# A change to a kernel

A Trainium2 kernel in raw Bass. Each change is traced through the code before it is run; then its result is given, and at the end why.

## The inputs

From the reference program:

~~~python
D_MODEL = 1024
BATCH = 1
SEQ = 512
DEPTH = 2
M_HEADS = 4
M_HEAD_DIM = 256
M_WIDTH = M_HEADS * M_HEAD_DIM
M_CHUNK = 128
CONV_WIDTH = 5
ATT_SLOTS = 8
ATT_HEAD_DIM = 64
ATT_PATTERNS = ((128, 1), (512, 4), (2048, 16))
N_PATTERNS = 3
ATT_HEADS = ATT_SLOTS * N_PATTERNS
ATT_WIDTH = ATT_HEADS * ATT_HEAD_DIM
ATT_OUT = ATT_SLOTS * ATT_HEAD_DIM
D_FF = -(-8 * D_MODEL // (3 * 256)) * 256
DN_ALPHA = (2 * DEPTH) ** 0.25
DN_BETA = (8 * DEPTH) ** -0.25
LN_EPS = 1e-5
NEG = -1e30
IN_SECTIONS = (2 * M_WIDTH, M_WIDTH, M_WIDTH, 4 * M_HEADS, 3 * ATT_WIDTH, 2 * D_MODEL)
N_IN = sum(IN_SECTIONS)
HEAD_DIM = 64
EPS = 1e-6
LRU_WIDTH = D_MODEL // 2
LRU_BLOCKS = 8
LRU_BLOCK = LRU_WIDTH // LRU_BLOCKS
LRU_CONV = 4
LRU_C = 8.0
SB_HEADS = 8
SB_WIDTH = SB_HEADS * HEAD_DIM
Q_BLOCK = 128
N_EVEN_SPLITS = 5
SWA_HEADS = D_MODEL // HEAD_DIM
SWA_KV_HEADS = 4
SWA_GROUP = SWA_HEADS // SWA_KV_HEADS
WINDOW = 128
D_FF_2 = 2816
FFN_CONV = 3
N_EVEN = (DEPTH + 1) // 2
def setup_inputs(seed=0):
    out = dict(first_inputs(seed))
    for name, value in second_inputs(seed + 1).items():
        if name != "x":
            out[name + "_2"] = value
    return out
def setup_inputs(seed=0):
    import zlib
    import numpy as np
    out = dict(_drawn_inputs(seed))
    spreads = {}
    factors = {'conv_w': 5.983,
     'conv_b': 64.0,
     'gn_w': 8.0,
     'b_ada': 5.513,
     'norm_mix_g_2': 8.0,
     'norm_ffn_g_2': 7.621,
     'ev_conv_b_2': 4.595,
     'ev_ba_2': 8.0,
     'ev_bx_2': 8.0,
     'ev_qn_g_2': 8.0,
     'ev_kn_g_2': 21.799,
     'od_qn_g_2': 24.319,
     'od_kn_g_2': 28.196,
     'od_sinks_2': 64.0,
     'ffn_conv_b_2': 8.0}
    for name, (base, spread) in spreads.items():
        noise = np.random.default_rng([zlib.crc32(name.encode()), seed]).standard_normal(out[name].shape)
        drawn = base * np.exp(spread * noise) if base else spread * noise
        out[name] = __import__('jax').numpy.asarray(drawn.astype(out[name].dtype))
    for name, factor in factors.items():
        out[name] = (out[name] * factor).astype(out[name].dtype)
    return out
~~~

## The kernel

This version passes the check below. Parts that the changes do not touch are left out, as marked.

~~~python
from contextlib import ExitStack
import numpy as np
import concourse.bass as bass
from concourse import mybir
from concourse.alu_op_type import AluOpType as ALU
F32 = mybir.dt.float32
F32R = mybir.dt.float32r
ACT = mybir.ActivationFunctionType
AX = mybir.AxisListType
S = 512
D = 1024
NT = D // 128
FF = 2816
FT = FF // 128
ALPHA = float(4 ** 0.25)
LN_EPS = 1e-5
# ... lines 17 to 20 left out
NRAW, NSPLIT, AHEAD = 5, 4, 3
CH = 1024
KB = 1024
BASE = 16512
# ... lines 25 to 60 left out
    at, plan = 0, {}
# ... lines 62 to 72 left out
    def rearrange(self, *_, **__):
        return self
# ... lines 75 to 85 left out
class Lane:
    def __init__(self, e, name, sems, count, at):
        self.e, self.name, self.sems, self.count, self.at, self.past = e, name, sems, count, at, {}
# ... lines 89 to 95 left out
    def wait_ge(self, sem, n):
        if n > self.past.get(sem, 0):
            self.past[sem] = n
            self.e.wait_ge(self.sems.get(sem), n)
    def prior(self):
        return self.name, self.count.get(self.name, 0)
    def af(self, o, i, f, *keys, **k):
        return self.e.activation(o, i, f, **k).then_inc(*self.done(*keys))
    def cp(self, o, i, *keys):
        if self.name == "act":
            return self.e.activation(o, i, ACT.Copy).then_inc(*self.done(*keys))
        return self.e.tensor_copy(o, i).then_inc(*self.done(*keys))
    def tt(self, o, a, b, op, *keys):
        return self.e.tensor_tensor(o, a, b, op).then_inc(*self.done(*keys))
    def ts(self, o, a, s1, s2, op0, op1, *keys):
        if s2 is None:
            return self.e.tensor_scalar(o, a, s1, None, op0).then_inc(*self.done(*keys))
        return self.e.tensor_scalar(o, a, s1, s2, op0, op1).then_inc(*self.done(*keys))
    def stt(self, o, a, s, b, op0, op1, *keys):
        return self.e.scalar_tensor_tensor(out=o, in0=a, scalar=s, in1=b, op0=op0, op1=op1).then_inc(*self.done(*keys))
    def recip(self, o, i, *keys):
        return self.e.reciprocal(o, i).then_inc(*self.done(*keys))
    def red(self, o, i, op, *keys, **k):
        return self.e.tensor_reduce(o, i, AX.X, op, **k).then_inc(*self.done(*keys))
# ... lines 120 to 126 left out
    def dma(self, o, i, sem, *keys):
        return self.e.dma_start(o, i).then_inc(*self.done(*keys, sem=sem, by=16))
    def mm(self, o, l, r, start, stop, *keys):
        m = self.e.matmul(o, l, r, start=start, stop=stop)
        return m.then_inc(*self.done(*keys)) if keys else m
# ... lines 132 to 134 left out
def program(nc, A, out, order):
# ... lines 136 to 138 left out
    lin_end = {} if dry else order["lin"]
# ... lines 140 to 142 left out
    def on(name, *key):
        return name, 0 if dry else known[name, key[0] if len(key) == 1 else key]
    def at(name, kb, shape, dt=F32, base=ARENA):
        if dry:
            return Null()
        n = names[name] = names.get(name, 0) + 1
        return nc.alloc_sbuf_tensor_at(f"{name}_{n}", list(shape), dt, offset=base + int(kb * KB))
# ... lines 150 to 153 left out
    his = [at(f"whi{i}", 20 + 4 * i, [128, CH], F32R, BASE) for i in range(NSPLIT)]
    los = [at(f"wlo{i}", 36 + 4 * i, [128, CH], F32R, BASE) for i in range(NSPLIT)]
    H = at("H", 52, [128, NT, S], F32, BASE)
    UH = at("UH", 68, [128, NT, S], F32R, BASE)
    UL = at("UL", 84, [128, NT, S], F32R, BASE)
# ... lines 159 to 164 left out
    AD = at("AD", cb, [128, 4, 48], F32, BASE)
    cb += 0.75
    SM = at("SM", cb, [128, 160], F32, BASE)
# ... lines 168 to 180 left out
    CS = SM[:, 0:16]
# ... lines 182 to 184 left out
    S1, B1, GB = (SM[:, 64 + 8 * i:72 + 8 * i] for i in range(3))
    EPS_LN, EPS_RMS, WARM = SM[:, 104:105], SM[:, 105:106], SM[:, 106:107]
    DN = SM[:, 120:128]
    def vec(name, i, j, n=1):
        a = plan[(name, i)][0] + j
        return VT[:, a:a + n]
    def ad(blk, j, t=0, n=8):
        return AD[:, blk, 8 * j + t:8 * j + t + n]
    PS = [Null()] * 8 if dry else [nc.psum_tensor(f"ps{i}", [128, 512], F32).__enter__() for i in range(8)]
    bank_out, turn = {}, {}
    LIN, LIN4, AUX, ADA = (0, 1), (0, 1, 2, 3), (4, 5, 6), (7,)
    def bank(p, group, key, *emptied_by):
        b = group[turn.get(group, 0) % len(group)]
        turn[group] = turn.get(group, 0) + 1
        for name, k in bank_out.get(b, ()):
            p.wait_ge(*on(name, k))
        bank_out[b] = emptied_by
        bank_of[key] = b
        return PS[b]
    def ps(key):
        return PS[bank_of.get(key, 0)]
    fed = {"pe": 0, "act": 0, "pool": 0, "fill": 0, "dfill": 0}
    def take(spec):
        i = fed["pe"]
        fed["pe"] += 1
        if dry:
            chunks.append(spec)
        assert chunks[i] == spec, (i, chunks[i], spec)
        return i
    rank = {}
    def split_slot(i):
        while len(rank) <= i:
            n = len(rank)
            rank[n] = 0 if n == 0 else rank[n - 1] + (1 if chunks[n - 1][0] else 0)
        return rank[i] % NSPLIT
    def landed(i):
        return f"w{i % NRAW}", 16 * (i // NRAW + 1)
    def sp_load(s, i):
        split, name, lay, k0, kn, c0, cw = chunks[i]
        if i >= NRAW:
            if chunks[i - NRAW][0]:
                s.wait_ge(*on("pool", "lo", i - NRAW))
            else:
                s.wait_ge(*on("dve", "acd", i - NRAW))
        src = A[name][lay][k0 * 128:(k0 + kn) * 128, c0:c0 + cw].rearrange("(t p) n -> p t n", p=128)
# ... lines 230 to 232 left out
    def act_split(a, upto):
        while fed["act"] < min(upto, len(chunks)):
            i = fed["act"]
            fed["act"] += 1
            if not chunks[i][0]:
                continue
            q, n = split_slot(i), chunks[i][4] * chunks[i][6]
            a.wait_ge(*landed(i))
            if q in free_after:
                a.wait_ge(*on("pe", "used", free_after[q]))
            free_after[q] = i
            a.cp(his[q][:, 0:n], raws[i % NRAW][:, 0:n], ("hi", i))
    def pool_split(g, upto):
        while fed["pool"] < min(upto, len(chunks)):
            i = fed["pool"]
            fed["pool"] += 1
            if not chunks[i][0]:
                continue
            q, n = split_slot(i), chunks[i][4] * chunks[i][6]
            g.wait_ge(*on("act", "hi", i))
            g.tt(los[q][:, 0:n], raws[i % NRAW][:, 0:n], his[q][:, 0:n].bitcast(F32), ALU.subtract, ("lo", i))
    def soon(*key):
        return lin_end[key] + 1 + AHEAD
    def pe_lin(p, jobs, KT, XH, XL, xw=None, group=LIN):
        banks = [bank(p, group, key, ev) for key, _, _, _, ev in jobs]
        for k0 in range(0, KT, 8):
            kn = min(8, KT - k0)
            cs = [take((True, name, lay, k0, kn, c0, 128)) for _, name, lay, c0, _ in jobs]
            for kt in range(kn):
                k = k0 + kt
                for job, i, o in zip(jobs, cs, banks):
                    q = split_slot(i)
                    wh, wl = (x[q][:, kt * 128:(kt + 1) * 128] for x in (his, los))
                    if kt == 0:
                        p.wait_ge(*on("act", "hi", i))
                    if xw:
                        p.wait_ge(*xw(k)[0])
                    p.mm(o[:, :], wh, XH[:, k, :], k == 0, False)
                    if kt == 0:
                        p.wait_ge(*on("pool", "lo", i))
                    p.mm(o[:, :], wl, XH[:, k, :], False, False)
                    if xw:
                        p.wait_ge(*xw(k)[1])
                    if kt < kn - 1:
                        p.mm(o[:, :], wh, XL[:, k, :], False, False)
                    else:
                        p.mm(o[:, :], wh, XL[:, k, :], False, k == KT - 1, ("used", i), job[0])
                        lin_end[job[0]] = i
    def pe_rows(p, key, name, lay, c0, blocks, group, emptied_by, XH, XL, xw, between=None):
        banks = [bank(p, group, key + (i,), emptied_by[i]) for i in range(len(blocks))]
        for k0 in range(0, NT, 2):
            i = take((True, name, lay, k0, 2, c0, 512))
            q = split_slot(i)
            p.wait_ge(*on("act", "hi", i))
            for kt in range(2):
                k = k0 + kt
                wh, wl = (x[q][:, kt * 512:(kt + 1) * 512] for x in (his, los))
                if xw:
                    p.wait_ge(*xw(k)[0])
                    p.wait_ge(*xw(k)[1])
                for b, ((cols, m), bk) in enumerate(zip(blocks, banks)):
                    o = bk[0:m, :]
                    p.mm(o, XH[:, k, cols], wh, k == 0, False)
                    if kt == 0 and b == 0:
                        p.wait_ge(*on("pool", "lo", i))
                    p.mm(o, XH[:, k, cols], wl, False, False)
                    end = kt == 1 and b == len(blocks) - 1
                    ks = ([("used", i)] if end else []) + ([key + (b,)] if k == NT - 1 else [])
                    p.mm(o, XL[:, k, cols], wh, False, k == NT - 1, *ks)
# ... lines 302 to 314 stand in the diff
            return
        p.wait_ge(*on("dve", "acc", u))
        o = bank(p, ADA, ("adr", u), ("dve", ("ad", u)))
# ... lines 318 to 333 stand in the diff
                w = raws[i % NRAW][:, kt * 512:(kt + 1) * 512]
                k = CS[:, 8 * (blk // 2) + 2 * n + kt:8 * (blk // 2) + 2 * n + kt + 1]
                ks = [("acd", i)] if kt else []
                if n + kt == 0:
                    v.ts(ACC[:, :], w, k, None, ALU.mult, None)
                else:
                    v.wait_ge(*v.prior())
                    v.stt(ACC[:, :], w, k, ACC[:, :], ALU.mult, ALU.add, *ks, *([("acc", u)] if n == 3 and kt else []))
            return
        v.wait_ge(*on("pe", "adr", u))
        if blk > 1:
            v.wait_ge(*on("dve", "vt", "all"))
        v.tt(AD[:, blk, 4 * q:4 * q + 4], ps(("adr", u))[:, 0:4],
             vec("b_ada" if blk < 2 else "ada_b_2", blk % 2, 4 * q, 4), ALU.add, ("ad", u))
    def wait_ada(v, blk, *js):
        for j in js:
            v.wait_ge(*on("dve", "ad", 12 * blk + 2 * j + 1))
# ... lines 351 to 356 stand in the diff
            for i in range(n):
                a, _ = plan[(name, i)]
                if nr == 1:
                    for x in range(2):
                        s.dma(rows[a % 128:a % 128 + 1, a // 128, 64 * x:64 * x + 64], A[name], sem, "all")
                    continue
                if name in ("c", "c_2", "ev_ba_2", "ev_bx_2", "ev_lam_2"):
                    src = A[name].rearrange("a (r p) -> (a r) p", p=128)
                elif name in ("conv_w", "ffn_conv_w_2", "ev_conv_w_2"):
                    src = A[name][i].rearrange("a (r p) -> (a r) p", p=128)
                else:
                    src = A[name][i].rearrange("(r p) -> r p", p=128)
                r = 0
                while r < nr:
                    t, q = divmod(a + r, 128)
                    m = min(nr - r, 128 - q)
                    s.dma(rows[q:q + m, t, :], src[r:r + m, :], sem, "all")
                    r += m
    def sp_program(s):
# ... lines 376 to 384 stand in the diff
                    s.dma(BG[:, j:j + 1], A["b_gates"][j].rearrange("(a b) -> a b", b=1), "misc", "all")
# ... lines 386 to 400 stand in the diff
                     *([("xt", kt)] if b == 3 else []))
    def dve_start(v):
        v.memset(EPS_LN, LN_EPS)
# ... lines 404 to 463 stand in the diff
            n = min(4, ngrp - t0)
            o = bank(p, AUX, ("vt", t0), ("dve", ("vt", t0)))
            for t in range(n):
                p.tr(o[:, t * 128:(t + 1) * 128], rows[:, t0 + t, :], ident, *([("vt", t0)] if t == n - 1 else []))
        o = bank(p, AUX, "skb", ("dve", "skb"))
        p.wait_ge(*on("misc", "all"))
        p.mm(o[:, 0:16], CO[0:1, C_ONE:C_ONE + 128], SK, True, True, "skb")
    def dve_vectors(v):
        for t0 in range(1, ngrp, 4):
            n = min(4, ngrp - t0)
            v.wait_ge(*on("pe", "vt", t0))
            v.cp(VT[:, t0 * 128:(t0 + n) * 128], ps(("vt", t0))[:, 0:n * 128], ("vt", t0), ("vt", "all"))
        v.wait_ge(*on("pe", "skb"))
        v.cp(SKB, ps("skb")[:, 0:16], "skb")
        lam = vec("ev_lam_2", 0, 0, 4)
        v.wait_ge(*on("dve", "vt", "all"))
        v.stt(C8, lam, -1.0, lam, ALU.mult, ALU.min, "c8a")
        v.ts(LM, lam, -1.0, 0.0, ALU.mult, ALU.max)
        for i, (vn, sc) in enumerate((("ev_qn_g_2", 0.125), ("ev_kn_g_2", 1.0),
                                      ("od_qn_g_2", 0.125), ("od_kn_g_2", 1.0))):
            v.ts(QG[:, i:i + 1], vec(vn, 0, 0, 1), sc, None, ALU.mult, None, "qg")
# ... lines 485 to 489 left out
    def dve_decay(v):
        v.wait_ge(*on("act", "c8b"))
        v.tt(C8, C8, LM, ALU.add)
        v.wait_ge(*v.prior())
        v.ts(C8, C8, 8.0, None, ALU.mult, None, "c8")
# ... lines 495 to 499 left out
    def lo_lane(nid, kt):
        return "pool" if nid != "n0" and kt in (1, 3, 5) else "dve"
    def xu(nid):
        return lambda k: (on("act", "uh", nid, k), on(lo_lane(nid, k), "ul", nid, k))
    def dve_lo(v, nid, kt, sq):
        if lo_lane(nid, kt) == "dve":
            v.wait_ge(*on("act", "uh", nid, kt))
            v.tt(UL[:, kt, :], sq[kt % 2][:, :], UH[:, kt, :].bitcast(F32), ALU.subtract, ("ul", nid, kt))
    def pool_lo(g, nid):
        sq = norm_tiles(nid)[0]
        for kt in (1, 3, 5):
            g.wait_ge(*on("act", "uh", nid, kt))
            g.tt(UL[:, kt, :], sq[kt % 2][:, :], UH[:, kt, :].bitcast(F32), ALU.subtract, ("ul", nid, kt))
    def pe_norm_ln(p, nid, mod):
        sq = norm_tiles(nid)[0]
        o = bank(p, AUX, ("var", nid), ("act", ("sd", nid)))
        for kt in range(NT):
            p.wait_ge(*on("act", "sqr", nid, kt))
            p.mm(o[:, :], ones, sq[kt % 2][:, :], kt == 0, kt == NT - 1, ("tot", nid, kt))
# ... lines 519 to 523 left out
    def dve_norm_ln(v, nid, rid, g, b, keep, mod, scaled_before):
        sq, R = norm_tiles(nid)
        if scaled_before:
            v.wait_ge(*on("act", "Hs", scaled_before, NT - 1))
# ... lines 528 to 537 left out
        for kt in range(NT):
            v.wait_ge(*on("dve", "H", rid, kt))
# ... lines 540 to 549 left out
        for kt in range(NT + 1):
# ... lines 551 to 559 left out
    def act_norm_ln(a, nid, mod):
        sq, R = norm_tiles(nid)
        for kt in range(NT):
# ... lines 563 to 577 left out
        for kt in range(NT):
            a.wait_ge(*on("dve", "s", nid, kt))
            a.cp(UH[:, kt, :], sq[kt % 2][:, :], ("uh", nid, kt))
    def act_scaled(a, nid, kt, keep):
        a.wait_ge(*on("dve", "gb", nid))
        a.wait_ge(*on("dve", "s", nid, kt))
        a.af(H[:, kt, :], H[:, kt, :], ACT.Identity, ("Hs", nid, kt), scale=keep, bias=GB[:, kt:kt + 1])
    def act_warm(a):
        a.wait_ge(*on("dve", "eps"))
        a.wait_ge(*a.prior())
        a.af(WARM, EPS_LN, ACT.Sqrt)
    def dve_norm_rms(v, nid, g, mod):
        sq, R = norm_tiles(nid)
# ... lines 591 to 598 left out
        for kt in range(NT + 1):
# ... lines 600 to 609 left out
    def act_norm_rms(a, nid, squares):
        sq, R = norm_tiles(nid)
# ... lines 612 to 615 left out
        for kt in range(NT):
# ... lines 617 to 622 left out
    def pe_residual(p, rid, name, lay, KT, XH, XL, xw, sums, emptied_by=None, fill=False):
        sq, part = sum_tiles(rid)
# ... lines 625 to 633 left out
        p.wait_ge(*on("dve", "part", rid, NT - 2))
        p.mm(o[:, :], ones, part[:, :], True, False)
        if sums == "means":
            p.wait_ge(*on("dve", "H", rid, NT - 1))
            p.mm(o[:, :], ones, H[:, NT - 1, :], False, True, ("sum", rid))
        else:
            p.wait_ge(*on("act", "sq", rid, NT - 1))
            p.mm(o[:, :], ones, sq[(NT - 2) % 2][:, :], False, True, ("sum", rid))
    def dve_residual(v, rid, gate, sums, kept, fill=False):
        sq, part = sum_tiles(rid)
        for m in range(NT):
# ... lines 645 to 648 left out
            v.stt(H[:, m, :], ps((rid, m))[:, :], gate[:, m:m + 1], H[:, m, :], ALU.mult, ALU.add, ("H", rid, m))
# ... lines 650 to 652 left out
            elif sums == "squares" and 0 < m < NT - 1:
                v.wait_ge(*v.prior())
                v.wait_ge(*on("act", "sq", rid, m))
                v.tt(part[:, :], part[:, :], sq[(m - 1) % 2][:, :], ALU.add, ("part", rid, m))
    def act_residual(a, rid, sums, chunks_to):
        if sums != "turned":
            act_warm(a)
        sq, part = sum_tiles(rid)
        for m in range(NT):
            act_split(a, chunks_to(m))
            if sums == "squares":
                if m > 2:
                    a.wait_ge(*on("dve", "part", rid, m - 2))
                a.wait_ge(*on("dve", "H", rid, m))
                a.af(part[:, :] if m == 0 else sq[(m - 1) % 2][:, :], H[:, m, :], ACT.Square, ("sq", rid, m))
            elif sums == "turned" and m:
# ... lines 669 to 671 left out
    OT = at("OT", 68, [128, 4, D], F32, BASE)
    stores = {3: (0, 4), 5: (4, 6), 6: (6, 7), 7: (7, 8)}
    def pe_turned(p, rid, kt):
        o = bank(p, AUX, ("ot", kt), ("act", ("ot", kt)))
        p.wait_ge(*on("dve", "H", rid, kt))
        for b in range(4):
            p.tr(o[:, b * 128:(b + 1) * 128], H[:, kt, b * 128:(b + 1) * 128], ident, *([("ot", kt)] if b == 3 else []))
# ... lines 679 to 681 left out
    def sp_store(s):
        dst = out[0].rearrange("(b p) d -> p b d", p=128)
        for kt in stores:
            c = slice(128 * stores[kt][0], 128 * stores[kt][1])
            s.wait_ge(*on("act", "ot", kt))
            s.dma(dst[:, :, c], OT[:, :, c], "out", "all")
        s.wait_ge(*on("out", "all"))
    att = []
    for _ in range(2):
        T = dict(YBH=at("YBH", 0, [128, 4, S], F32R), YBL=at("YBL", 8, [128, 4, S], F32R),
                 NUM=at("NUM", 16, [128, 3, 4, S]), VA=[at(f"VA{i}", 40 + 10 * i, [128, 5, 512]) for i in range(2)],
                 qk=ring("qk", 60, 4, 640), sx=ring("sx", 70, 3, 1024), pt=ring("pt", 82, 2, 1024),
                 ND0=at("ND0", 90, [128, 1024]), RR=at("RR", 70, [8, 3, 2, S]), MI=at("MI", 82, [8, 2, S]))
        att.append(T)
    A_LIN, A_SC, A_TR, A_PV = (0, 1), (2, 3), (4, 5), (6,)
    def v_blocks(g):
        if g:
            return [(slice(q, S, 4), 128) for q in range(4)]
        return ([(slice(0, 64), 64)] + [(slice(64 + 128 * i, 192 + 128 * i), 128) for i in range(3)]
                + [(slice(448, 512), 64)])
    def p_jobs(g):
        if g:
            return [(b, 0, 128, b) for b in range(4)]
        return [(0, 64, 64, 0), (0, 128, 128, 1), (1, 0, 128, 1), (1, 128, 128, 2),
                (2, 0, 128, 2), (2, 128, 128, 3), (3, 0, 128, 3), (3, 128, 64, 4)]
    def qk_tile(P, which):
        g, j = divmod(P, 4)
        return 4112 + 1536 * which + g * 512 + j * 128
    def copy_lane(n, half):
# ... lines 711 to 716 stand in the diff
            bl = v_blocks(g)
            pe_rows(p, ("V", lay, g), "w_in", lay, 4112 + 3072 + g * 512, bl, (0, 1, 2, 3) if g else (0, 1, 2, 3, 4),
                    [(v_lane(i), ("VA", lay, g, i)) for i in range(len(bl))], UH, UL, xw)
# ... lines 720 to 730 stand in the diff
                v_rows(g + 1, None)
            if n < 22:
                qk(n // 2 + 1, n % 2)
            if n < 24:
                W, po, P = 256 if g == 0 else 128, 64 * (n % 2), n // 2
                q, k = T["qk"][2 * (P % 2)], T["qk"][2 * (P % 2) + 1]
                for w in range(2):
                    p.wait_ge(*on("act", "qk", lay, P, w))
                if g == 0:
                    p.wait_ge(*on("pool", "pad", lay))
                nb = 2 if g == 0 else 1
                os = [bank(p, A_SC, ("sc", lay, n, i), ("dve", ("sc", lay, n, i))) for i in range(nb)]
                for b in range(4):
                    c0 = b * W % 512
                    p.mm(os[b * W // 512][:, c0:c0 + W], q[po:po + 64, b * 128:(b + 1) * 128],
                         k[po:po + 64, b * 128:b * 128 + W], True, True,
                         *([("sc", lay, n, b * W // 512)] if (b + 1) * W % 512 == 0 else []))
            if 0 < n < 25:
# ... lines 749 to 753 left out
                for half in range(len(jobs) // 4):
                    o = bank(p, A_TR, ("tr", lay, m, half), (copy_lane(m, half), ("pt", lay, m, half)))
                    for i in range(4):
                        b, c0, w, _ = jobs[4 * half + i]
                        p.tr(o[0:w, i * 128:(i + 1) * 128], sc[:, b * W + c0:b * W + c0 + w], ident,
                             *([("tr", lay, m, half)] if i == 3 else []))
            if n > 1:
# ... lines 761 to 765 left out
                if m % 8 == 0:
                    for i in range(len(v_blocks(gm))):
                        p.wait_ge(*on(v_lane(i), "VA", lay, gm, i))
                if m % 2 == 0:
                    pv = bank(p, A_PV, ("pv", lay, m // 2), ("act", ("NUM", lay, m // 2)))
                po = 64 * (m % 2)
                for i, (b, c0, w, vb) in enumerate(jobs):
                    p.mm(pv[po:po + 64, b * 128:(b + 1) * 128], T["VA"][gm % 2][0:w, vb, hm * 64:(hm + 1) * 64],
                         pt[0:w, i * 128:(i + 1) * 128], gm > 0 or i % 2 == 0, gm > 0 or i % 2 == 1,
                         *([("pv", lay, m)] if i == len(jobs) - 1 else []))
            pe_fill(p)
    def copy_pt(e, lay, m, half):
# ... lines 778 to 785 left out
        elif half == 0:
# ... lines 787 to 791 left out
    def copy_v(e, lay, g):
        for i, (_, m) in enumerate(v_blocks(g)):
            if v_lane(i) == e.name:
                if g == 2:
                    e.wait_ge(*on("pe", "pv", lay, 7))
                e.wait_ge(*on("pe", "V", lay, g, i))
                e.cp(att[lay]["VA"][g % 2][0:m, i, :], ps(("V", lay, g, i))[0:m, :], ("VA", lay, g, i))
    def act_attention(a, lay, scaled):
        T = att[lay]
        def qk(P, which):
            g = P // 4
            act_split(a, soon("qk", lay, P, which))
            t, o = T["qk"][2 * (P % 2) + which], ps(("qk", lay, P, which))
            if P > 1:
                a.wait_ge(*on("pe", "sc", lay, 2 * P - 3, 1 if 2 * P - 3 < 8 else 0))
            a.wait_ge(*on("pe", "qk", lay, P, which))
            if which and g == 0:
                a.cp(t[:, 64:576], o[:, :], ("qk", lay, P, which))
                return
            src = o[:, :] if g == 0 else o[:, :].rearrange("p (m r) -> p r m", r=4)
            dst = t[:, 0:512] if g == 0 else t[:, 0:512].rearrange("p (r m) -> p r m", r=4)
            a.af(dst, src, ACT.Copy, ("qk", lay, P, which), scale=1.0 if which else 0.125)
# ... lines 814 to 823 stand in the diff
                for c in range(4):
                    act_split(a, soon("V", lay, g + 1, "c", c))
                copy_v(a, lay, g + 1)
            if n < 22:
                qk(n // 2 + 1, n % 2)
            if 0 < n < 25:
                for half in range(len(p_jobs((n - 1) // 8)) // 4):
                    if copy_lane(n - 1, half) == "act":
                        copy_pt(a, lay, n - 1, half)
            if n < 24:
                h, sc, W = n % 8, T["sx"][n % 3], 256 if g == 0 else 128
                a.wait_ge(*on("dve", "mx", lay, n))
                for b in range(4):
                    a.af(sc[:, b * W:(b + 1) * W], sc[:, b * W:(b + 1) * W], ACT.Exp,
                         *([("ex", lay, n)] if b == 3 else []),
                         bias=ST[:, g, 0, b, h:h + 1], accum_out=ST[:, g, 1, b, h:h + 1])
            if n > 1 and n % 2:
                P = (n - 2) // 2
                g2, j = divmod(P, 4)
# ... lines 843 to 851 left out
    def dve_attention(v, lay):
# ... lines 853 to 856 left out
        for n in range(26):
            g, h = divmod(n, 8)
# ... lines 859 to 862 left out
            if n < 24:
# ... lines 864 to 868 left out
                if g == 0:
                    for i in range(2):
                        c = slice(512 * i, 512 * i + 512)
                        v.wait_ge(*on("pe", "sc", lay, n, i))
                        v.stt(sc[:, c], T["ND0"][:, c], sl, ps(("sc", lay, n, i))[:, :], ALU.mult, ALU.add,
# ... lines 874 to 910 left out
    def copy_sums(e, lay, kd):
        RR = att[lay]["RR"]
        for g in range(3):
            o = ps(("tt", lay, g, kd))
            e.wait_ge(*on("pe", "tt", lay, g, kd))
            src = o[0:8, :] if g == 0 else o[0:8, :].rearrange("p (r m) -> p r m", r=4)
# ... lines 917 to 974 left out
    for _ in range(2):
        T = dict(VM=at("VM", 46, [128, 4, D]), G4=at("G4", 62, [4, 4, S]), Z16=at("Z16", 40, [128, S]),
                 ONE=at("ONE", 42, [4, S]), RT=at("RT", 86, [4, 4, S]), NR=at("NR", 86, [4, 2, S]),
                 mq=[at(f"mq{i}", 70 + 2 * i, [128, S]) for i in range(6)], YA=at("YA", 16, [128, NT, S]),
                 PD=[at("PF", 32, [128, 1280]), at("PB", 37, [128, 1280])],
                 xr=[at(f"xr{i}", 42 + 2 * i, [128, S]) for i in range(2)],
                 PX=[at("PX0", 82, [128, 384]), at("PX1", 94, [128, 384])],
# ... lines 982 to 1001 left out
    def pe_item(p, lay, x):
# ... lines 1003 to 1005 left out
        if x[0] == "mq":
            _, h, i = x
# ... lines 1008 to 1011 left out
    def pe_mlstm(p, lay):
# ... lines 1013 to 1015 left out
        for half in range(2):
# ... lines 1017 to 1020 left out
            if half == 0:
                p.wait_ge(*on("dve", "ge", lay))
                o = bank(p, (4, 5, 6), ("cl", lay), ("dve", ("cl", lay)))
                for r in range(4):
                    src = (T["G4"][:, 0, :], T["G4"][:, 2, :], T["RT"][:, 0, :], T["RT"][:, 1, :])[r]
# ... lines 1026 to 1030 left out
        for it in range(5):
            h = it - 1
            for sub in range(4):
# ... lines 1034 to 1064 left out
                if it < 4 and sub > 1:
                    d = sub - 2
                    p.wait_ge(*on("dve", "PD", lay, it, 3, d))
                    for b in range(4):
                        for half in range(2):
                            p.wait_ge(*on(v_lane(b), "VM", lay, half, b))
# ... lines 1071 to 1078 left out
                    if d:
                        o = bank(p, M_AUX, ("dn", lay, it), ("act", ("dn", lay, it)))
                        for e in range(2):
                            p.wait_ge(*on("pool", "px", lay, it, e))
                            for tb in range(4):
                                f = tb * 128 if e else (tb - 1) * 128
                                w = (0, BO[3] + 384)[e]
                                src = T["PD"][e][:, w:w + 128] if tb == (0, 3)[e] else T["PX"][e][:, f:f + 128]
# ... lines 1087 to 1089 left out
    def act_mlstm(a, lay):
# ... lines 1091 to 1093 left out
        a.wait_ge(*on("misc", "all"))
# ... lines 1095 to 1132 left out
        for it in range(5):
# ... lines 1134 to 1194 left out
    def taps(v, q, key, n, mid, w, b, last):
        o = ps(key)
        v.ts(q[:, 0:S], o[:, :], w(mid), b, ALU.mult, ALU.add)
        ks = [k for k in range(n) if k != mid]
# ... lines 1199 to 1203 left out
    def dve_mlstm(v, lay):
# ... lines 1205 to 1246 left out
        def diagonal(h, t):
            sb, d = divmod(t, 2)
            c0, c1, _ = span(d, sb)
# ... lines 1250 to 1271 left out
        for it in range(5):
            h = it - 1
            for sub in range(4):
# ... lines 1275 to 1304 left out
                if it < 4 and sub < 2:
                    ts = range(4 * sub, 4 * sub + 4)
# ... lines 1307 to 1319 left out
    def pool_mlstm(g, lay):
# ... lines 1321 to 1327 left out
        for it in range(4):
            for sub in range(4):
                if m_items(it, sub):
                    pool_split(g, lin_end[m_item_key(lay, m_items(it, sub))] + AHEAD)
                if sub < 2:
                    for t in range(4 * sub, 4 * sub + 4):
                        sb, d = divmod(t, 2)
                        c0, c1, _ = span(d, sb)
# ... lines 1336 to 1338 left out
                if sub == 1:
                    for d in range(2):
                        P, X = T["PD"][d], T["PX"][d]
# ... lines 1342 to 1351 left out
    for _ in range(2):
# ... lines 1353 to 1358 left out
    def pe_gating(p, lay):
        T, A = gt[lay], att[lay]
# ... lines 1361 to 1377 left out
    def xs(lay):
# ... lines 1379 to 1465 left out
    def pe_ffn(p, f, nid):
        T = ff[f]
        n1, n2, _ = T["names"]
# ... lines 1469 to 1557 left out
    def pe_even(p, nid):
# ... lines 1559 to 1564 left out
        def gates(i):
            p.wait_ge(*on("dve", "xr", i))
            p.wait_ge(*on("bd", "all"))
# ... lines 1568 to 1603 left out
        for h in range(8):
# ... lines 1605 to 1615 left out
            if h == 0:
                for b in range(4):
                    p.wait_ge(*on(v_lane(b), "EV", b))
# ... lines 1619 to 1626 left out
    def act_even(a):
        a.wait_ge(*on("pool", "bd"))
        for w, wn in enumerate(("ev_wa_2", "ev_wx_2")):
            for par in range(2):
                src = A[wn][0].rearrange("(t x) k j -> x k t j", x=2)[par]
# ... lines 1632 to 1714 left out
                e.cp(EV["V"][:, b, :], ps(("EV", b))[:, :], ("EV", b))
# ... lines 1716 to 1815 left out
    def pe_odd(p, nid):
# ... lines 1817 to 1820 left out
        cs = [take((True, "od_w_in_2", 0, 4 * i, 4, 1280, 256)) for i in range(2)]
        for b in range(4):
            o = bank(p, LIN4, ("OV", b), (v_lane(b), ("OV", b)))
            for k in range(NT):
                i, n, c = cs[k // 4], k % 4, slice(128 * b, 128 * b + 128)
                wh, wl = (x[split_slot(i)][:, n * 256:(n + 1) * 256] for x in (his, los))
                if b == 0 and n == 0:
                    p.wait_ge(*on("act", "hi", i))
                p.mm(o[:, 0:256], UH[:, k, c], wh, k == 0, False)
                if b == 0 and n == 0:
                    p.wait_ge(*on("pool", "lo", i))
                p.mm(o[:, 0:256], UH[:, k, c], wl, False, False)
                ks = ([("OV", b)] if k == 7 else []) + ([("used", i)] if b == 3 and n == 3 else [])
# ... lines 1834 to 1844 left out
        for n in range(19):
# ... lines 1846 to 1851 left out
            if n < 16:
                i, po, kv = n // 2, 64 * (n % 2), n // 4
                p.wait_ge(*on("dve", "hk", "q", i // 4, i % 4))
                p.wait_ge(*on("kd", "all"))
                os = [bank(p, (0, 1), ("os", n, x), ("dve", ("os", n, x))) for x in range(2)]
# ... lines 1857 to 1869 left out
            if n >= 3:
                m = n - 3
                i, po, kv, pt = m // 2, 64 * (m % 2), m // 4, T["pt"][m % 2]
                if m == 0:
                    for b in range(4):
                        p.wait_ge(*on(v_lane(b), "OV", b))
# ... lines 1876 to 1905 left out
                a.cp(T["V"][:, b, :], ps(("OV", b))[:, 0:256], ("OV", b))
# ... lines 1907 to 1949 left out
    def dve_odd(v):
# ... lines 1951 to 1955 left out
                v.cp(T["V"][:, b, :], ps(("OV", b))[:, 0:256], ("OV", b))
        v.wait_ge(*on("pe", "OV", 3))
        v.cp(T["V"][:, 3, :], ps(("OV", 3))[:, 0:256], ("OV", 3))
# ... lines 1959 to 1962 left out
        for n in range(19):
            if n == 4:
                dve_head_scale(v, ("q", 1), [T["QT"][:, 4 + i, :] for i in range(4)], QG[:, 2:3])
            if n < 16:
# ... lines 1967 to 1969 left out
                if n == 0:
                    v.wait_ge(*on("mk", "all"))
                for x in range(2):
                    c = slice(512 * x, 512 * x + 512)
                    v.wait_ge(*on("pe", "os", n, x))
                    v.tt(sc[:, c], ps(("os", n, x))[:, :], T["MK"][:, c], ALU.add, ("os", n, x))
# ... lines 1976 to 1981 left out
            if 1 <= n < 17:
# ... lines 1983 to 1989 left out
                for b in range(4):
                    c = slice(b * 256, (b + 1) * 256)
                    v.ts(sc[:, c], sc[:, c], dn[:, b:b + 1], None, ALU.mult, None, *([("on", m)] if b == 3 else []))
# ... lines 1993 to 2000 left out
            if n >= 3 and (n - 3) % 2:
                i = (n - 3) // 2
                v.wait_ge(*on("act", "oyh", i))
                v.tt(T["YL"][:, i, :], ps(("opv", i))[:, :], T["YH"][:, i, :].bitcast(F32), ALU.subtract, ("oyl", i))
    def pool_odd(g, after):
# ... lines 2006 to 2008 left out
        for i in range(2):
            pool_split(g, soon("ok", i))
        pool_split(g, soon("ov"))
        for i in range(8):
            pool_split(g, soon("oq", i))
    def last(rid):
        return on("pe", (rid, NT - 1))
    def mod_of(nid):
        return {"n1": (0, 4, 3), "n2": (1, 1, 0), "n3": (1, 4, 3), "n5": (2, 1, 0), "n6": (2, 4, 3), "n7": (3, 1, 0),
                "n8": (3, 4, 3)}[nid]
    def tensor(e):
        p = Lane(e, "pe", sems, count, at_)
        pe_start(p)
        for lay in range(2):
# ... lines 2023 to 2026 left out
            pe_residual(p, f"r{n}", "w_out", lay, NT, gt[lay]["SH"], gt[lay]["SL"], xs(lay), "means",
# ... lines 2028 to 2036 left out
        pe_residual(p, "r5", "ffn_w_down_2", 0, FT, ff[2]["GH"], ff[2]["GL"], xg(2), "squares", ("act", ("sd", "n7")), True)
        pe_odd(p, "n7")
        pe_residual(p, "r6", "od_w_out_2", 0, NT, OD["YH"], OD["YL"], xo, "squares", ("act", ("sd", "n8")))
        pe_ffn(p, 3, "n8")
        pe_residual(p, "r7", "ffn_w_down_2", 1, FT, ff[3]["GH"], ff[3]["GL"], xg(3), "turned", None, True)
    def scalar(e):
        a = Lane(e, "act", sems, count, at_)
        act_start(a)
        for lay in range(2):
            n = 2 * lay
            for kt in range(NT):
# ... lines 2048 to 2054 stand in the diff
            act_norm_ln(a, f"n{n + 1}", True)
            act_ffn(a, lay, lambda kt: act_scaled(a, f"n{n + 1}", kt, ALPHA))
            act_residual(a, f"r{n + 1}", "means", lambda m: soon(f"r{n + 1}", m))
            act_norm_ln(a, f"n{n + 2}", lay == 0)
        act_norm_rms(a, "n5", ("ton", "n4", NT - 1))
        act_even(a)
        act_residual(a, "r4", "squares", lambda m: soon("r4", m))
        act_norm_rms(a, "n6", ("sum", "r4"))
        act_ffn(a, 2, None)
        act_residual(a, "r5", "squares", lambda m: soon("r5", m))
        act_norm_rms(a, "n7", ("sum", "r5"))
# ... lines 2066 to 2070 left out
    def vector(e):
        v = Lane(e, "dve", sems, count, at_)
        dve_start(v)
        for lay in range(2):
# ... lines 2075 to 2081 left out
            dve_residual(v, f"r{n}", ad(lay, 2), "means", lambda m: on("act", "Hs", h, m), True)
            dve_norm_ln(v, f"n{n + 1}", f"r{n}", vec("ln1_g", lay, 0, 8), vec("ln1_b", lay, 0, 8), ALPHA,
                        mod_of(f"n{n + 1}"), "n2" if lay else None)
            dve_ffn(v, lay)
            h1 = f"n{n + 1}"
            dve_residual(v, f"r{n + 1}", ad(lay, 5), "means", lambda m: on("act", "Hs", h1, m), True)
            dve_norm_ln(v, f"n{n + 2}", f"r{n + 1}", vec("ln2_g", lay, 0, 8), vec("ln2_b", lay, 0, 8),
                        1.0 if lay else ALPHA, None if lay else mod_of("n2"), f"n{n + 1}")
        dve_norm_rms(v, "n5", vec("norm_mix_g_2", 0, 0, 8), mod_of("n5"))
        dve_even(v)
        dve_residual(v, "r4", ad(2, 2), "squares", lambda m: on("dve", "Hn", m))
        dve_norm_rms(v, "n6", vec("norm_ffn_g_2", 0, 0, 8), mod_of("n6"))
        dve_ffn(v, 2)
        dve_residual(v, "r5", ad(2, 5), "squares", lambda m: on("dve", "H", "r4", m), True)
        dve_norm_rms(v, "n7", vec("norm_mix_g_2", 1, 0, 8), mod_of("n7"))
        dve_odd(v)
        dve_residual(v, "r6", ad(3, 2), "squares", lambda m: on("dve", "H", "r5", m))
        dve_norm_rms(v, "n8", vec("norm_ffn_g_2", 1, 0, 8), mod_of("n8"))
        dve_ffn(v, 3)
        dve_residual(v, "r7", ad(3, 5), "turned", lambda m: on("dve", "H", "r6", m), True)
    def gpsimd(e):
        g = Lane(e, "pool", sems, count, at_)
        pool_start(g)
        for lay in range(2):
            n = 2 * lay
            pool_attention(g, lay, f"n{n}", last("r1") if lay else on("pe", "xt", NT - 1))
# ... lines 2108 to 2153 left out
def kernel(**inputs):
# ... lines 2155 to 2159 left out
    arrays, A = {}, {}
    consts = dict(zip(("const", "nd0", "swa"), shape_constants()))
    for name in _INS + list(consts):
        a = consts[name] if name in consts else _np.ascontiguousarray(inputs[name])
        arrays[f"in_{name}"] = a
        A[name] = nc.dram_tensor(f"in_{name}", a.shape, _mybir.dt.from_np(a.dtype), kind="ExternalInput").ap()
# ... lines 2166 to 2170 left out
~~~

## The check

Each version is built for the chip and then run in the instruction-level simulator with its race detector on. The run must end, and the outputs must be finite and agree with the reference within bounds. A version can fail by a data race, a semaphore race, a deadlock, NaN or inf, wrong values, a read of memory that it has not written, or a refusal by the build. The simulator fills memory that was never written with NaN and refuses most reads of bytes that still belong to an earlier tile.

## Change 1, to the kernel above

~~~diff
--- before.py
+++ after.py
@@ -302,13 +302,15 @@
             lin_end[key + ("c", k0 // 2)] = i
             if between:
                 between(k0 // 2)
+    FILL = [3, 1] + list(range(4, 48))
     def unit_of(u):
         return u // 12, u % 12
     def pe_fill(p):
-        u, n = divmod(fed["fill"], 5)
+        at, n = divmod(fed["fill"], 5)
         fed["fill"] += 1
-        if u >= 48:
+        if at >= len(FILL):
             return
+        u = FILL[at]
         blk, q = unit_of(u)
         if n < 4:
             ada_chunk[u, n] = take((False, ("w_ada", "ada_w_2")[blk // 2], blk % 2, 2 * n, 2, 512 * q, 512))
@@ -318,16 +320,17 @@
         for m in range(4):
             p.mm(o[:, m:m + 1], ACC[:, m * 128:(m + 1) * 128], onec, True, True, *([("adr", u)] if m == 3 else []))
     def dve_fill(v):
-        u, n = divmod(fed["dfill"], 5)
+        at, n = divmod(fed["dfill"], 5)
         fed["dfill"] += 1
-        if u >= 48:
+        if at >= len(FILL):
             return
+        u = FILL[at]
         blk, q = unit_of(u)
         if n < 4:
             i = ada_chunk[u, n]
             v.wait_ge(*landed(i))
-            if u and n == 0:
-                v.wait_ge(*on("pe", "adr", u - 1))
+            if at and n == 0:
+                v.wait_ge(*on("pe", "adr", FILL[at - 1]))
             if n == 0:
                 v.wait_ge(*on("act", "cs", blk // 2))
             for kt in range(2):
@@ -351,6 +354,7 @@
     rows = at("rows", 0, [128, ngrp, 128])
     X0 = at("X0", 8, [128, 4, D])
     sqt = at("sqt", 24, [128, D])
+    W0 = [at(f"W0_{i}", 28 + 16 * i, [128, NT, 512]) for i in range(2)]
     ncol = SM[:, 128:136]
     def vec_loads(s, some, sem):
         for name, nr, n in some:
@@ -376,9 +380,13 @@
         s.wait_ge(*on("pool", "rows"))
         vec_loads(s, VECS[:3], "v0")
         s.dma(CO[:, :], A["const"], "const", "all")
+        for b in range(4):
+            s.dma(X0[:, b, :], A["x"][0][128 * b:128 * b + 128, :], f"x{b}", "all")
+        for i, q in enumerate(FIRST):
+            for c in range(4):
+                src = A["w_ada"][0][256 * c:256 * c + 256, 512 * q:512 * q + 512].rearrange("(t p) n -> p t n", p=128)
+                s.dma(W0[i][:, 2 * c:2 * c + 2, :], src, f"u{i}{c}", "all")
         for i in range(len(chunks)):
-            if i == NRAW:
-                s.dma(X0[:, :, :], A["x"][0].rearrange("(b p) d -> p b d", p=128), "x", "all")
             if i == 17:
                 vec_loads(s, VECS[3:], "v1")
                 for j in range(2):
@@ -386,15 +394,22 @@
                 s.dma(SK, A["od_sinks_2"], "misc", "all")
             sp_load(s, i)
         sp_store(s)
+    FIRST = (2, 0)
     def pe_start(p):
         p.wait_ge(*on("const", "all"))
         p.wait_ge(*on("v0", "all"))
-        o = bank(p, AUX, "vt0", ("dve", ("vt", 0)))
+        o = bank(p, (0,), "vt0", ("dve", ("vt", 0)))
         p.tr(o[:, 0:128], rows[:, 0, :], ident, "vt0")
-        for _ in range(20):
-            pe_fill(p)
+        p.wait_ge(*on("act", "cs", 0))
+        for i, q in enumerate(FIRST):
+            os = [bank(p, (0, 1, 2, 3, 4, 5, 6, 7), ("adf", q, m), ("dve", ("adf", q, m))) for m in range(4)]
+            for k in range(NT):
+                p.wait_ge(*on(f"u{i}{k // 2}", "all"))
+                for m in range(4):
+                    p.mm(os[m][:, 0:1], W0[i][:, k, m * 128:(m + 1) * 128], CS[:, k:k + 1], k == 0, k == NT - 1,
+                         *([("adf", q, m)] if k == NT - 1 else []))
         for kt in range(NT):
-            o = bank(p, (0, 1, 2, 3, 4, 5, 6), ("xt", kt), ("act", ("Hs", "n0", kt)))
+            o = bank(p, (0, 1, 2, 3), ("xt", kt), ("act", ("xh", kt)))
             p.wait_ge(*on("dve", "xn", 3))
             for b in range(4):
                 p.tr(o[:, b * 128:(b + 1) * 128], X0[:, b, kt * 128:(kt + 1) * 128], ident,
@@ -404,60 +419,77 @@
         v.memset(EPS_RMS, RMS_EPS, "eps")
         v.wait_ge(*on("pe", "vt0"))
         v.cp(VT[:, 0:128], ps("vt0")[:, 0:128], ("vt", 0))
-        for n in range(20):
-            dve_fill(v)
-            b, part = divmod(n - 7, 3)
-            if not 0 <= b < 4:
-                continue
-            xb, m, r = X0[:, b, :], ncol[:, b:b + 1], ncol[:, 4 + b:5 + b]
-            if part == 0:
-                v.wait_ge(*on("x", "all"))
-                v.red(m, xb, ALU.add)
-                v.wait_ge(*v.prior())
-                v.ts(m, m, 1.0 / D, None, ALU.mult, None)
-                v.wait_ge(*v.prior())
-                v.ts(xb, xb, m, None, ALU.subtract, None, ("xc", b))
-            elif part == 1:
-                v.wait_ge(*on("act", "xv", b))
-                v.ts(r, r, 1.0 / D, LN_EPS, ALU.mult, ALU.add, ("xe", b))
-            else:
-                v.wait_ge(*on("act", "xs", b))
-                v.recip(r, r)
-                v.wait_ge(*v.prior())
-                v.ts(xb, xb, r, None, ALU.mult, None, ("xn", b))
-        wait_ada(v, 0, 0, 1)
-        v.ts(S1, ad(0, 1), 1.0, None, ALU.add, None)
+        for b in range(4):
+            xb, m = X0[:, b, :], ncol[:, b:b + 1]
+            v.wait_ge(*on(f"x{b}", "all"))
+            v.red(m, xb, ALU.add)
+            v.wait_ge(*v.prior())
+            v.ts(m, m, 1.0 / D, None, ALU.mult, None)
+            v.wait_ge(*v.prior())
+            v.ts(xb, xb, m, None, ALU.subtract, None, ("xc", b))
+        r = ncol[:, 4:8]
+        v.wait_ge(*on("act", "xv", 3))
+        v.ts(r, r, 1.0 / D, LN_EPS, ALU.mult, ALU.add, "xe")
+        v.wait_ge(*on("act", "xs"))
+        v.recip(r, r)
         v.wait_ge(*v.prior())
+        for b in range(4):
+            v.ts(X0[:, b, :], X0[:, b, :], ncol[:, 4 + b:5 + b], None, ALU.mult, None, ("xn", b))
+        for q in FIRST:
+            for m in range(4):
+                v.wait_ge(*on("pe", "adf", q, m))
+                v.tt(AD[:, 0, 4 * q + m:4 * q + m + 1], ps(("adf", q, m))[:, 0:1], vec("b_ada", 0, 4 * q + m), ALU.add,
+                     ("adf", q, m), ("ad", q))
         sq = norm_tiles("n0")[0]
         for kt in range(NT + 1):
+            if kt == 4:
+                dve_lo(v, "n0", 3, sq)
+                dve_fill(v)
+                v.wait_ge(*on("dve", "ad", 3))
+                v.wait_ge(*on("dve", "ad", 1))
+            if kt in (0, 4):
+                v.wait_ge(*v.prior())
+                v.ts(S1[:, kt:kt + 4], ad(0, 1, kt, 4), 1.0, None, ALU.add, None)
+                v.wait_ge(*v.prior())
             if kt < NT:
                 if kt > 1:
                     v.wait_ge(*on("act", "uh", "n0", kt - 2))
                     v.wait_ge(*on("dve", "ul", "n0", kt - 2))
-                v.wait_ge(*on("pe", "xt", kt))
-                v.ts(sq[kt % 2][:, :], ps(("xt", kt))[:, :], S1[:, kt:kt + 1], ad(0, 0, kt, 1), ALU.mult, ALU.add,
-                     ("s", "n0", kt))
-            if kt:
+                v.wait_ge(*on("act", "xh", kt))
+                v.ts(sq[kt % 2][:, :], H[:, kt, :], S1[:, kt:kt + 1], ad(0, 0, kt, 1), ALU.mult, ALU.add, ("s", "n0", kt))
+            if kt and kt != 4:
                 dve_lo(v, "n0", kt - 1, sq)
+            for _ in range((2, 2, 3, 2, 0, 0, 0, 0, 0)[kt]):
+                dve_fill(v)
     def act_start(a):
         a.wait_ge(*on("dve", "vt", 0))
         for i, cn in enumerate(("c", "c_2")):
             a.af(CS[:, 8 * i:8 * i + 8], vec(cn, 0, 0, 8), ACT.Silu, ("cs", i))
+        act_warm(a)
         for b in range(4):
-            r = ncol[:, 4 + b:5 + b]
             a.wait_ge(*on("dve", "xc", b))
-            a.af(sqt[:, :], X0[:, b, :], ACT.Square, ("xv", b), accum_out=r)
-            a.wait_ge(*on("dve", "xe", b))
-            a.af(r, r, ACT.Sqrt, ("xs", b))
-        act_split(a, 16 + AHEAD)
+            a.wait_ge(*a.prior())
+            a.af(sqt[:, :], X0[:, b, :], ACT.Square, ("xv", b), accum_out=ncol[:, 4 + b:5 + b])
+        a.wait_ge(*on("dve", "xe"))
+        a.af(ncol[:, 4:8], ncol[:, 4:8], ACT.Sqrt, "xs")
+        for kt in range(NT):
+            a.wait_ge(*on("pe", "xt", kt))
+            a.cp(H[:, kt, :], ps(("xt", kt))[:, :], ("xh", kt))
+            if kt == 1:
+                act_split(a, lin_end["V", 0, 0, "c", 1] + 1)
         sq = norm_tiles("n0")[0]
         for kt in range(NT):
+            if kt == 4:
+                act_split(a, lin_end["V", 0, 0, "c", 3] + 1)
             a.wait_ge(*on("dve", "s", "n0", kt))
             a.cp(UH[:, kt, :], sq[kt % 2][:, :], ("uh", "n0", kt))
-            a.af(H[:, kt, :], ps(("xt", kt))[:, :], ACT.Copy, ("Hs", "n0", kt), scale=ALPHA)
+    def act_first_scaled(a, kt):
+        a.wait_ge(*on("dve", "s", "n0", kt))
+        a.wait_ge(*on("act", "xh", kt))
+        a.af(H[:, kt, :], H[:, kt, :], ACT.Copy, ("Hs", "n0", kt), scale=ALPHA)
     def pool_start(g):
         g.memset(rows[:, :, :], 0.0, "rows")
-        pool_split(g, 16 + AHEAD)
+        pool_split(g, lin_end["V", 0, 0, "c", 3] + 1)
     def pe_vectors(p):
         p.wait_ge(*on("v1", "all"))
         for t0 in range(1, ngrp, 4):
@@ -711,6 +743,42 @@
         return ("act", "dve")[(half + n % 2) % 2]
     def v_lane(i):
         return ("act", "dve")[i % 2]
+    def pe_first(p, lay, nid):
+        bl = v_blocks(0)
+        vb = [bank(p, (0, 1, 2, 3, 4), ("V", lay, 0, i), (v_lane(i), ("VA", lay, 0, i))) for i in range(len(bl))]
+        qb = [bank(p, (5, 6), ("qk", lay, 0, w), ("act", ("qk", lay, 0, w))) for w in range(2)]
+        there = xu(nid)
+        for c in range(4):
+            i = take((True, "w_in", lay, 2 * c, 2, 4112 + 3072, 512))
+            lin_end["V", lay, 0, "c", c] = i
+            if c % 2 == 0:
+                qc = [take((True, "w_in", lay, 2 * c, 4, qk_tile(0, w), 128)) for w in range(2)]
+            for kt in range(2):
+                k = 2 * c + kt
+                p.wait_ge(*there(k)[0])
+                p.wait_ge(*there(k)[1])
+                p.wait_ge(*on("act", "hi", i))
+                p.wait_ge(*on("pool", "lo", i))
+                wh, wl = (x[split_slot(i)][:, kt * 512:(kt + 1) * 512] for x in (his, los))
+                for b, ((cols, m), bk) in enumerate(zip(bl, vb)):
+                    o = bk[0:m, :]
+                    p.mm(o, UH[:, k, cols], wh, k == 0, False)
+                    p.mm(o, UH[:, k, cols], wl, False, False)
+                    ks = ([("used", i)] if kt and b == len(bl) - 1 else []) + ([("V", lay, 0, b)] if k == NT - 1 else [])
+                    p.mm(o, UL[:, k, cols], wh, False, k == NT - 1, *ks)
+                for w in range(2):
+                    j, n = qc[w], k % 4
+                    p.wait_ge(*on("act", "hi", j))
+                    p.wait_ge(*on("pool", "lo", j))
+                    wh, wl = (x[split_slot(j)][:, n * 128:(n + 1) * 128] for x in (his, los))
+                    p.mm(qb[w][:, :], wh, UH[:, k, :], k == 0, False)
+                    p.mm(qb[w][:, :], wl, UH[:, k, :], False, False)
+                    ks = ([("used", j)] if n == 3 else []) + ([("qk", lay, 0, w)] if k == NT - 1 else [])
+                    p.mm(qb[w][:, :], wh, UL[:, k, :], False, k == NT - 1, *ks)
+                    lin_end["qk", lay, 0, w] = j
+                if lay == 0 and k in (1, 2):
+                    for _ in range(5):
+                        pe_fill(p)
     def pe_attention(p, lay, nid):
         T = att[lay]
         def v_rows(g, xw):
@@ -720,11 +788,9 @@
         def qk(P, which):
             pe_lin(p, [(("qk", lay, P, which), "w_in", lay, qk_tile(P, which), ("act", ("qk", lay, P, which)))],
                    NT, UH, UL)
-        v_rows(0, xu(nid))
+        pe_first(p, lay, nid)
         if lay == 0:
             pe_vectors(p)
-        qk(0, 0)
-        qk(0, 1)
         for n in range(26):
             g, h = divmod(n, 8)
             if n % 8 == 5 and g < 2:
@@ -814,10 +880,10 @@
         for c in range(4):
             act_split(a, soon("V", lay, 0, "c", c))
         copy_v(a, lay, 0)
+        qk(0, 0)
+        qk(0, 1)
         if lay == 0:
             act_vectors(a)
-        qk(0, 0)
-        qk(0, 1)
         for n in range(26):
             g = n // 8
             if n % 8 == 5 and g < 2:
@@ -2048,7 +2114,7 @@
                 a.wait_ge(*on("act", "uh", f"n{n}", kt))
                 a.wait_ge(*on(lo_lane(f"n{n}", kt), "ul", f"n{n}", kt))
             a.dma(att[lay]["ND0"][:, :], A["nd0"], "nd0", ("lay", lay))
-            act_attention(a, lay, (lambda kt: act_scaled(a, "n2", kt, ALPHA)) if lay else None)
+            act_attention(a, lay, (lambda kt: act_scaled(a, "n2", kt, ALPHA)) if lay else (lambda kt: act_first_scaled(a, kt)))
             act_mlstm(a, lay)
             act_gating(a, lay)
             act_residual(a, f"r{n}", "means", lambda m: soon(f"r{n}", m))
~~~

### Trace

1. Hunks in order.
- `FILL`, `pe_fill`, `dve_fill`: units 2 and 0 leave the fill list, and the order becomes 3, 1, 4..47. Touches ACC, bank 7 and keys "adr", "acc", "acd".
- `W0`: two new [128,8,512] fp32 tiles at arena KiB 28-44 and 44-60.
- `sp_program`: x arrives as four DMAs (`x0..x3`) and W0 as eight (`u00..u13`), ahead of the chunk loop.
- `pe_start`: "vt0" on bank 0; eight "adf" groups with one output column each; "xt" on banks 0-3, emptied by act "xh".
- `dve_start`: the norm of x is batched, AD is filled from "adf", S1 is written in halves, and fills are interleaved.
- `act_start`, `act_first_scaled`, `pool_start`: new copy into H, new split bounds, and the scaling by ALPHA is deferred.
- `pe_first`: V and qk merged; V on banks 0-4, qk on 5-6, ten fills at k = 1, 2.
- `act_attention`: qk(0,·) moves ahead of `act_vectors`, and `scaled` is set for lay 0.

2. PSUM banks at the start. `turn` is kept per group, while `bank_out` is kept per bank. "vt0" takes bank 0. The adf q=2 groups take banks 0-3, and bank 0 waits on dve ("vt",0). The q=0 groups take banks 4-7. Each group has its own bank and starts with `k == 0`, so no start flag clears another group's bits. "xt" 0..3 wait on dve ("adf",2,m), and "xt" 4..7 wait on act ("xh",0..3). In `pe_first`, banks 0-3 wait on "xh" 4..7, bank 4 on ("adf",0,0), and banks 5, 6 on ("adf",0,1..2). The first "adr" on bank 7 waits on ("adf",0,3). Every reuse carries a wait.

3. Start-up cycle. DVE reaches "xn" with the x DMAs, pe "vt0" and act "xv"/"xs" needed. It then drains "adf", which PE issues before its wait on "xn". ACT then copies "xh". This chain has no cycle. CS is read by PE after `p.wait_ge(*on("act", "cs", 0))`. `vec("b_ada", ...)` reads VT without a wait of its own on the DVE copy ("vt",0), but `v.prior()` waits lie between. Whether `v.red` and unkeyed ops raise the count depends on `done`, which is left out.

4. Chunk order for lay 0. c=0 gives V0=0, q=1, k=2. The fills at k=1 give unit 3 = chunks 3..6. c=1 gives V1=7, and the fills at k=2 give unit 1 = chunks 8..11. c=2 gives V2=12, q=13, k=14, and c=3 gives V3=15. Split ranks map chunks 0,1,2,7 to slots 0,1,2,3, and chunks 12,13,14,15 to slots 0,1,2,3. Raw slots are i % 5.

5. SP loads. Chunk 5 needs lo 0, chunk 6 needs lo 1 and chunk 7 needs lo 2. Chunks 8..11 need acd 3..6. Chunk 12 needs lo 7, and chunks 13..16 need acd 8..11. ACT's split at kt == 1 runs to `lin_end["V",0,0,"c",1] + 1` = 8, so hi 0,1,2,7 come with no "used" wait. Pool follows. None of these needs DVE, and chunk 7 lands.

6. DVE fills, counts (2,2,3,2) plus one at kt=4, ten in total as on PE.
- kt0: s0, then unit 3 n0, n1.
- kt1: s1, lo0, then n2, n3, which raises ("acc",3).
- kt2: s2, lo1, then unit 3 n=4 waits on pe ("adr",3). PE issues that after k=1, which needs ul 1, already produced. Unit 1 n0, n1 follow on chunks 8, 9, whose loads needed acd 3, 4.
- kt3: s3, lo2, then n2, n3, which raises ("acc",1).
- kt4: lo3, then the fill waits on ("adr",1). PE issues that after k=2, needing chunk 7, ul 2 and ("ad",3). All exist.
The ACC overwrite at unit 1 n0 waits on `FILL[at - 1]` = 3. No cycle up to k=3.

7. Does ACT's split at kt == 4 block? It runs to 16. Hi 12 needs used 0 (k=1), hi 13 and 14 need used 1, 2 (k=3, n == 3), and hi 15 needs used 7 (k=3). PE at k=3 needs uh 3, issued before the split, and ul 3, issued at the head of DVE's kt=4. The loads 13..15 need acd 8..10, raised by kt3. The split completes and uh 4 follows. For lay 1 the chunks are V0,q,k,V1,V2,q,k,V3, and Pool's split bounds of the preceding phase are left out. In `act_attention` the bound `soon` = index+4 at c=0 can reach V2, which needs used V0 (k=1). That needs hi and lo of the first three chunks and uh/ul, all issued earlier. PE holds at most four slots at once, which equals NSPLIT.

8. AD and S1. Unit q writes AD columns 4q..4q+3. S1[0:4] reads `ad(0,1,0,4)` = columns 8..11 (q=2), and the shift reads columns 0..3 (q=0); both are written by the adf adds, followed by `v.prior()`. At kt=4, columns 12..15 and 4..7 are covered by waits on ("ad",3) and ("ad",1). W0[i][:, k, m-block] holds rows 128k.., matching CS[:, k] = silu(c). The product equals what ACC summed. Operands are fp32 SBUF with a PSUM output, the same form as the one-column "adr" matmul.

9. H. ACT writes H ("xh"), DVE reads it after waiting "xh", and `act_first_scaled` waits on both "s" and "xh" before scaling in place. Where `scaled(kt)` is called is left out. The key ("Hs","n0",kt) is still produced for the residual.

10. ACT neighbours. `act_warm` waits on "eps". The Squares share sqt and are chained with `a.prior()`. The Sqrt waits on "xe", which waited on "xv" 3, and the chain covers b = 0..2. The "xn" wait on b=3 covers the DVE count of the earlier three.

11. W0 aliasing. Arena 28-60 KiB overlaps NUM (16-40), VA0 (40-50) and VA1 (50-60). VA0 is written after pe ("V",0,0,i), which comes later on PE than the adf matmuls; MATMULs complete in program order, as the Trainium skill, "PSUM — Partial Sum Buffer", states. NUM follows "pv" in the same way. W0 is clear of rows, X0 (8-24) and sqt (24-28). ND0 at 90 and the qk pads at 60+ are outside it. The addresses of `norm_tiles("n0")` are left out; s0 is written after DVE waited on all eight adf groups, so W0 reads are finished either way. An overlap of sq with X0 is covered only for transposes already done: s0 waits on "xh" 0, as it earlier waited on "xt" 0.

12. Semaphores. "x" becomes four names and eight `u` names are added, eleven more. Each has one DMA and a full wait of 16, so no partial count can meet a wait. The allocator is left out.

13. `pe_vectors` now follows qk. "vt" and "skb" take AUX banks 4, 5, 6 in turn, waiting on act ("VA",0,0,4) and act "qk". ACT issues `copy_v` and qk(0,·) before `act_vectors`, so the reorder removes the cycle that would otherwise form. With 46 units of five calls, the later `wait_ada` points get a fill count shifted two units in place: ten calls now end with units 0-3 done, the state twenty calls gave before.

14. Weighing. No certain fault appears in the printed lines. The riskiest new access is the reuse of W0's bytes by VA0, closed by `e.wait_ge(*on("pe", "V", lay, g, i))`. The tightest loop is ACT's split at kt == 4, closed by `dve_lo(v, "n0", 3, sq)` ahead of the fill. Residual risk lies in omitted split bounds for lay 1 and in the semaphore allocation. The forecast is a pass.

Verdict before the run: it passes the check (chance of passing: 66 in 100).

### Result

The version passed the check. It also gave the right result on a Trainium2 chip.

## Why change 1 passed

A near version failed with a semaphore race:

~~~text
SemaphoreRace: DVE (I-20503) waits for semaphore $111 x_done >= 16, which can be met by SP (I-26614) (incremented it to 16) and also by SP (I-26617) (incremented it to 64): on hardware the wait may pass after either.
~~~

From that version to this one (the hunks that bear on the fault; 5 others are left out):

~~~diff
--- before.py
+++ after.py
@@ -382,9 +382,9 @@
         s.dma(CO[:, :], A["const"], "const", "all")
         for b in range(4):
-            s.dma(X0[:, b, :], A["x"][0][128 * b:128 * b + 128, :], "x", b)
+            s.dma(X0[:, b, :], A["x"][0][128 * b:128 * b + 128, :], f"x{b}", "all")
         for i, q in enumerate(FIRST):
             for c in range(4):
                 src = A["w_ada"][0][256 * c:256 * c + 256, 512 * q:512 * q + 512].rearrange("(t p) n -> p t n", p=128)
-                s.dma(W0[i][:, 2 * c:2 * c + 2, :], src, f"u{i}", c)
+                s.dma(W0[i][:, 2 * c:2 * c + 2, :], src, f"u{i}{c}", "all")
         for i in range(len(chunks)):
             if i == 17:
@@ -405,5 +405,5 @@
             os = [bank(p, (0, 1, 2, 3, 4, 5, 6, 7), ("adf", q, m), ("dve", ("adf", q, m))) for m in range(4)]
             for k in range(NT):
-                p.wait_ge(*on(f"u{i}", k // 2))
+                p.wait_ge(*on(f"u{i}{k // 2}", "all"))
                 for m in range(4):
                     p.mm(os[m][:, 0:1], W0[i][:, k, m * 128:(m + 1) * 128], CS[:, k:k + 1], k == 0, k == NT - 1,
@@ -422,5 +422,5 @@
         for b in range(4):
             xb, m = X0[:, b, :], ncol[:, b:b + 1]
-            v.wait_ge(*on("x", b))
+            v.wait_ge(*on(f"x{b}", "all"))
             v.red(m, xb, ALU.add)
             v.wait_ge(*v.prior())
~~~

The most exposed place is the new group of loads that SP issues back to back with no wait between them: four into `X0` and eight into `W0`. Each is consumed piece by piece.

The near version put the four `X0` loads on one semaphore, `"x", b`, and DVE waited with `on("x", b)`. Four increments of 16 give 64, and the first wait asks for 16. The message names that wait: `x_done >= 16` could be met by I-26614 (to 16) or by I-26617 (to 64), likely the loads of b = 0 and b = 3.

The rule comes from the message and from the Trainium skill, "DMA: Bandwidth & Descriptors". DMAs issued with no wait between them need not complete in issue order, and with a shared semaphore a later transfer's increments can then fill the count while the earlier one has not landed. `v.red(m, xb, ALU.add)` could then read a stale block.

This version gives every load its own semaphore, `f"x{b}", "all"` and `f"u{i}{c}", "all"`, so 16 can come only from that one transfer. The shared `f"u{i}"` of the near version had the same form, four loads on one name; the message does not report it. Before the change, `"x"` carried a single DMA of all of `X0`, so its 16 had one source.

The trace in hindsight. Step 12 decided it: one DMA per name, waited at the full 16; 4 + 8 − 1 = 11 added names is right. Step 7 is false in one point: `act_split` runs while `fed["act"] < min(upto, len(chunks))`, so the bound index+4 at c=0 ends at V1. V2 and the second q and k are first reached at c=1, and they need "used" of V0 (k=1) and of the first q and k (k=3). These need hi and lo up to V1 and uh/ul, all issued earlier, so no cycle follows. Step 5's "None of these needs DVE" holds only after ACT's copy "xh" 1, which itself depends on DVE's "xn" and "adf"; step 3 covers that chain. The recounts of chunk order (V at 0, 7, 12, 15), split slots, the ten fills and the bank waits hold.

Resting on left-out lines: step 3 (`done`), step 7 (lay 1 split bounds), step 9 (the call of `scaled`), step 11 (addresses of `norm_tiles("n0")`), step 12 (the allocator), and step 13's later `wait_ada` points. The pass settles these for the build and the simulated run: the semaphores fit, no cycle formed, no race was reported. Step 11 closed a possible overlap of sq with `X0` only in part; the result settles it, not the printed code.

To carry over. When one load is split into several DMAs that are in flight together and consumed piece by piece, check that each waited piece has its own semaphore, or that the wait is for the full total. A partial count on a DMA semaphore shared by transfers in flight together does not say which transfer has landed.
